# Two-layer conditioned mixer with convolution, token gating and routed sixteen-expert feed-forward

A Trainium2 kernel in raw Bass, and a series of changes to it. Each change is traced through the code, then its result is given.

Each engine runs one instruction stream, and the compute streams loop over `DEPTH` = 2 layers. The sync engine streams weights into `ring`, six slots that take 40 mixer units per layer and then three matrices for each of 16 experts. TensorE fills eight PSUM banks in rotation, while ScalarE and VectorE drain them and do the modulation, convolution, normalisation and routing. In the expert loop each expert handles 1 to 4 blocks of 64 slots, counted at run time in `blocks_i`, and every engine but GPSIMD keeps a running block number in a register. Semaphores that only count up order the engines: `unit_in` for loads, `bank_full` and `drained` for banks, and a family such as `xe_ready`, `pick_ready` and `y_ready` that is compared with the block number.

## The inputs

The reference program's inputs, by name, type and shape:

~~~text
x: float32 [1, 256, 1024]
c: float32 [1, 1024]
w_ada: float32 [2, 1024, 6144]
b_ada: float32 [2, 6144]
w_in: float32 [2, 1024, 7168]
sc_conv: float32 [2, 3, 1024]
cv_conv: float32 [2, 31, 1024]
cv_conv_b: float32 [2, 1024]
cv_ln_g: float32 [2, 1024]
cv_ln_b: float32 [2, 1024]
sg_ln_g: float32 [2, 1024]
sg_ln_b: float32 [2, 1024]
sg_w: float32 [2, 8, 128, 128]
sg_b: float32 [2, 8, 128]
w_branch: float32 [2, 3, 1024, 1024]
w_gate: float32 [2, 1024, 3, 1024]
b_gate: float32 [2, 3, 1024]
w_o: float32 [2, 1024, 1024]
ln1_g: float32 [2, 1024]
ln1_b: float32 [2, 1024]
w_router: float32 [1024, 16]
b_router: float32 [16]
w1: float32 [2, 16, 1024, 512]
w3: float32 [2, 16, 1024, 512]
w2: float32 [2, 16, 512, 1024]
ln2_g: float32 [2, 1024]
ln2_b: float32 [2, 1024]
~~~

## The kernel

This version passes the check below. Parts that the changes do not touch are left out, as marked.

~~~python
from contextlib import ExitStack
import concourse.bass as bass
from concourse import mybir
F32 = mybir.dt.float32
I32 = mybir.dt.int32
ALU = mybir.AluOpType
ACT = mybir.ActivationFunctionType
AX_X = mybir.AxisListType.X
P = 128
DEPTH = 2
D = 1024
T = 256
TT = T // P
KD = D // P
HALF = D // 2
MT = HALF // P
SC_TAPS, CV_TAPS = 3, 31
HEADS = 8
EXPERTS, GROUPS = 16, 4
PER_GROUP = EXPERTS // GROUPS
TOP_K = 2
DE = 512
KE = DE // P
BLOCK = 64
SLOTS = TOP_K * T
ALPHA = (2.0 * DEPTH) ** 0.25
LN_EPS = 1e-5
BIG = 4096.0
RING = 6
SLOT = KD * HALF
BANKS = 8
BANK = 512
SHIFT1, SCALE1, SHIFT2, SCALE2 = 0, 1, 2, 3
SC_W = 4
CV_W = SC_W + SC_TAPS
CV_B = CV_W + CV_TAPS
CV_G, CV_LB = CV_B + 1, CV_B + 2
B_GATE = CV_B + 3
N_CHAN = B_GATE + 3
ROW_SG, ROW_LN1, ROW_LN2, ROW_GATE = 0, 3, 5, 7
N_ROWS = 9
C_ID, C_PREC = 0, P
C_TRI16 = 2 * P
C_IOTA = C_TRI16 + EXPERTS * EXPERTS
N_CONST = C_IOTA + SLOTS
ADA_PARTS = [0, 0, 1, 1, 2, 2, 3, 3, 4, 4, 5, 5]
UNITS = [("ada", 0), ("ada", 1), ("ada", 2), ("ada", 3),
         ("in", 8), ("in", 6), ("in", 9), ("in", 7),
         ("in", 12), ("ada", 4), ("in", 13), ("ada", 5),
         ("in", 2), ("in", 4), ("ada", 6), ("in", 3), ("in", 5), ("ada", 7),
         ("in", 0), ("in", 1), ("ada", 8), ("in", 10), ("in", 11), ("ada", 9),
         ("gate", (0, 0)), ("gate", (0, 1)), ("ada", 10), ("branch", (0, 0)), ("branch", (0, 1)),
         ("ada", 11), ("gate", (2, 0)), ("gate", (2, 1)), ("branch", (2, 0)), ("branch", (2, 1)),
         ("gate", (1, 0)), ("gate", (1, 1)), ("branch", (1, 0)), ("branch", (1, 1)),
         ("o", 0), ("o", 1)]
UNIT = {u: i for i, u in enumerate(UNITS)}
MIX = [len(range(s, len(UNITS), RING)) for s in range(RING)]
MOE_PAIRS = EXPERTS // 2
PER_SLOT = [m + MOE_PAIRS for m in MIX]
def bank_uses():
    uses = [(("ada", i), "dve") for i in range(4)]
    uses += [(("turn1", i), "act" if i % 2 == 0 else "dve") for i in range(KD // 2)]
    drains = {"in": {8: "act", 9: "act", 6: "dve", 7: "dve", 12: "act", 13: "act", 2: "act", 3: "act",
# ... lines 64 to 78 left out
USES = bank_uses()
USE = {what: i for i, (what, _) in enumerate(USES)}
N_USES = len(USES)
N_DRAINED = {e: sum(w == e for _, w in USES) for e in ("act", "dve")}
DRAINED = {what: (e, sum(w == e for _, w in USES[:i + 1])) for i, (what, e) in enumerate(USES)}
DVE_CHAIN = 186
def build(nc, x, c_cols, w_ada, w_in, w_gate, w_branch, w_o, w1, w3, w2, w_router, b_router,
          sg_wt, chan, rows, consts, out):
    ctx = ExitStack()
    with ctx:
        def sb(name, shape, dt=F32):
            return ctx.enter_context(nc.sbuf_tensor(name, shape, dt))
        def sem(name):
            return ctx.enter_context(nc.semaphore(name))
# ... lines 93 to 96 left out
        gate_row = sb("gate_row", [P, 2, D])
        chan_sb = sb("chan_sb", [P, DEPTH, N_CHAN, KD])
        mod = sb("mod", [P, 4, KD])
        c_act = sb("c_act", [P, KD])
# ... lines 101 to 114 left out
        CV_PAD = CV_TAPS - 1
        SC_PAD = SC_TAPS - 1
# ... lines 117 to 120 left out
        def part(n):
            at[0] += n
            return shared[:, at[0] - n:at[0]]
# ... lines 124 to 141 left out
        SORTED = SLOTS + BLOCK
# ... lines 143 to 155 left out
        psum = [ctx.enter_context(nc.psum_tensor(f"bank{b}", [P, BANK], F32)) for b in range(BANKS)]
        moe_sum = [[psum[2 * n + h] for h in range(2)] for n in range(TT)]
        ps_h1, ps_h3, ps_turn, ps_y = psum[4], psum[5], psum[6], psum[7]
        params_in = sem("params_in")
        consts_ready = sem("consts_ready")
        c_ready = sem("c_ready")
        unit_in = [sem(f"unit_in{s}") for s in range(RING)]
# ... lines 163 to 173 left out
        yc_ready = sem("yc_ready")
        cv_ready, cv_centred, cv_squared, cv_normed, yb_ready = (
            sem("cv_ready"), sem("cv_centred"), sem("cv_squared"), sem("cv_normed"), sem("yb_ready"))
        merged_ready = sem("merged_ready")
        max_ready, exp_ready = sem("max_ready"), sem("exp_ready")
        mask_ready, onehot_ready, blocks_ready = sem("mask_ready"), sem("onehot_ready"), sem("blocks_ready")
        moe_zeroed, pos_step = sem("moe_zeroed"), sem("pos_step")
        xe_ready, pick_ready = sem("xe_ready"), sem("pick_ready")
        h1_ready, h3_ready, silu_ready, hid_ready = sem("h1_ready"), sem("h3_ready"), sem("silu_ready"), sem("hid_ready")
        turn_ready, turned_ready, y_ready, y_copied = sem("turn_ready"), sem("turned_ready"), sem("y_ready"), sem("y_copied")
        moe_ready, ln2_done, out_done = sem("moe_ready"), sem("ln2_done"), sem("out_done")
        passed = {e: sem(f"passed_{e}") for e in ("SP", "Pool", "DVE")}
        ada_v = w_ada.rearrange("l (k p) n -> l p k n", p=P)
        in_v = w_in.rearrange("l (k p) n -> l p k n", p=P)
        gate_v = w_gate.rearrange("l (k p) b n -> l p k b n", p=P)
        branch_v = w_branch.rearrange("l b (k p) n -> l b p k n", p=P)
        o_v = w_o.rearrange("l (k p) n -> l p k n", p=P)
        w1_v = w1.rearrange("l e (k p) f -> l e p k f", p=P)
        w3_v = w3.rearrange("l e (k p) f -> l e p k f", p=P)
        w2_v = w2.rearrange("l e (k p) n -> l e p k n", p=P)
        def slot(s, k=KD):
            return ring[:, s, :].rearrange("p (k n) -> p k n", k=k)
        def unit_dram(u, l):
            what, n = UNITS[u]
            cols = lambda i: slice(i * HALF, (i + 1) * HALF)
            if what == "ada":
                return ada_v[l][:, :, cols(n)]
            if what == "in":
                return in_v[l][:, :, cols(n)]
            if what == "gate":
                return gate_v[l][:, :, n[0], cols(n[1])]
            if what == "branch":
                return branch_v[l, n[0]][:, :, cols(n[1])]
            return o_v[l][:, :, cols(n)]
        def alone(eng):
            eng.sem_inc(passed[eng.engine.name], 1)
        def unit_loaded(eng, l, u):
            eng.wait_ge(unit_in[u % RING], 16 * (l * PER_SLOT[u % RING] + u // RING + 1))
        def unit_read(eng, l, u):
            what, n = UNITS[u]
            if what == "ada":
                eng.wait_ge(ada_ready, len(ADA_PARTS) * l + n + 1)
            else:
                filled(eng, l, (what, n, 1))
        def filled(eng, l, what):
            eng.wait_ge(bank_full, l * N_USES + USE[what] + 1)
        def after_drain(eng, l, what):
            who, n = DRAINED[what]
            eng.wait_ge(drained[who], l * N_DRAINED[who] + n)
        def bank(what):
            return psum[USE[what] % BANKS]
        block = ctx.enter_context(nc.Block())
        @block.sync
        def _(sp):
            sp.dma_start(c_act[:], c_cols).then_inc(params_in, 16)
            sp.dma_start(x_tok[:], x.rearrange("(n p) d -> p n d", p=P)).then_inc(params_in, 16)
            sp.dma_start(ident[:], consts[:, C_ID:C_ID + P]).then_inc(params_in, 16)
            sp.dma_start(chan_sb[:], chan).then_inc(params_in, 16)
            sp.dma_start(prec[:], consts[:, C_PREC:C_PREC + P]).then_inc(params_in, 16)
            sp.dma_start(router_sb[:], w_router.rearrange("(k p) e -> p k e", p=P)).then_inc(params_in, 16)
            sp.dma_start(brout_sb[:], b_router.partition_broadcast(P)).then_inc(params_in, 16)
            done = sp.alloc_register("blocks_done")
            sp.reg_mov(done, 0)
            with sp.Fori(0, DEPTH) as l:
                for u in range(len(UNITS)):
                    if u < RING:
                        sp.wait_ge(y_ready, sp.snap(done))
                    else:
                        unit_read(sp, l, u - RING)
                    alone(sp)
                    sp.dma_start(slot(u % RING), unit_dram(u, l)).then_inc(unit_in[u % RING], 16)
                def expert(e, s0, wait):
                    for i, (src, k) in enumerate(((w1_v, KD), (w3_v, KD), (w2_v, KE))):
                        wait(s0 + i)
                        alone(sp)
                        sp.dma_start(slot(s0 + i, k), src[l, e]).then_inc(unit_in[s0 + i], 16)
                for e in range(2):
                    expert(e, 3 * e, lambda s: unit_read(sp, l, max(range(s, len(UNITS), RING))))
                sp.wait_ge(blocks_ready, l + 1)
                alone(sp)
                with sp.Fori(1, MOE_PAIRS) as pair:
                    for q in range(2):
                        n = sp.value_load(blocks_i[0:1, bass.ds(2 * pair + (q - 2), 1)], min_val=1, max_val=T // BLOCK)
                        sp.reg_add(done, done, n)
                        expert(2 * pair + q, 3 * q, lambda s: sp.wait_ge(y_ready, sp.snap(done)))
                for e in (EXPERTS - 2, EXPERTS - 1):
                    n = sp.value_load(blocks_i[0:1, e:e + 1], min_val=1, max_val=T // BLOCK)
                    sp.reg_add(done, done, n)
            sp.wait_ge(ln2_done, DEPTH * TT)
            sp.dma_start(out.rearrange("(n p) d -> p n d", p=P), x_tok[:]).then_inc(out_done, 16)
            sp.wait_ge(out_done, 16)
        @block.gpsimd
        def _(pool):
            nc.gpsimd.memset(ones[:], 1.0).then_inc(consts_ready, 1)
            nc.gpsimd.memset(mean_w[:], 1.0 / D).then_inc(consts_ready, 1)
            nc.gpsimd.memset(eps[:], LN_EPS).then_inc(consts_ready, 1)
            with pool.Fori(0, DEPTH) as l:
                pool.wait_ge(ln2_done, l * TT)
                pool.dma_start(row_buf[:, 0:3, :], rows[l, ROW_SG:ROW_SG + 3].partition_broadcast(P)).then_inc(rows_in, 16)
                pool.dma_start(gate_row[:, :, :], rows[l, ROW_GATE:ROW_GATE + 2].partition_broadcast(P)).then_inc(gates_in, 16)
                pool.dma_start(sg_wm, sg_wt[l]).then_inc(sgw_in, 16)
                nc.gpsimd.memset(cv_in[:, :, 0:CV_PAD], 0.0).then_inc(pads_ready, 1)
                nc.gpsimd.memset(sc_in[:, :, 0:SC_PAD], 0.0).then_inc(pads_ready, 1)
                pool.wait_ge(sgw_in, 16 * (l + 1))
                alone(pool)
                nc.gpsimd.affine_select(out=sg_wm, in_=sg_wm, compare_op=ALU.is_ge, fill=0.0, base=0,
                                        pattern=[[0, HEADS], [1, P]], channel_multiplier=-1).then_inc(sgw_masked, 1)
                pool.wait_ge(yc_ready, (HEADS // 2) * (l + 1))
                pool.dma_start(row_buf[:, 0:2, :], rows[l, ROW_LN1:ROW_LN1 + 2].partition_broadcast(P)).then_inc(rows_in, 16)
                pool.wait_ge(ln1_done, TT * (l + 1))
                pool.dma_start(row_buf[:, 0:2, :], rows[l, ROW_LN2:ROW_LN2 + 2].partition_broadcast(P)).then_inc(rows_in, 16)
                pool.dma_start(iota, consts[:, C_IOTA:C_IOTA + SLOTS]).then_inc(moe_consts_in, 16)
                pool.dma_start(tri16, consts[:, C_TRI16:C_IOTA].rearrange("p (a b) -> p a b", a=EXPERTS)).then_inc(moe_consts_in, 16)
                nc.gpsimd.memset(sorted_ch[:, :, SLOTS:SORTED], 0.0).then_inc(moe_zeroed, 1)
                nc.gpsimd.memset(y_e, 0.0).then_inc(moe_zeroed, 1)
                nc.gpsimd.memset(turned, 0.0).then_inc(moe_zeroed, 1)
        @block.scalar
        def _(act):
            act.wait_ge(params_in, 16 * 7)
            nc.scalar.activation(c_act[:], c_act[:], ACT.Silu).then_inc(c_ready, 1)
            act.wait_ge(consts_ready, 3)
            n_blk = act.alloc_register("act_block")
            act.reg_mov(n_blk, 0)
            def turn(l, name, which, shift, scale):
                for i in range(0, KD // 2, 2):
                    filled(act, l, (name, i))
                    for j in range(2):
                        k = 2 * i + j
                        ins = nc.scalar.activation(u_ch[:, k, :], bank((name, i))[:, j * T:(j + 1) * T], ACT.Identity,
                                                   bias=mod[:, shift, k:k + 1], scale=mod[:, scale, k:k + 1])
                    ins.then_inc(drained["act"], 1)
            def pairs(l, unit, dst, func):
                for i in range(2):
                    filled(act, l, (*unit, i))
                    nc.scalar.activation(dst(i), bank((*unit, i))[:], func).then_inc(drained["act"], 1)
            def two(buf, col, i):
                k = MT * col + 2 * i
                return buf[:, k:k + 2, :].rearrange("p k t -> p (k t)")
            def gates(l, b, dst):
                for col in range(2):
                    for i in range(2):
                        filled(act, l, ("gate", (b, col), i))
                        for j in range(2):
                            k = MT * col + 2 * i + j
                            ins = nc.scalar.activation(dst[:, k, :], bank(("gate", (b, col), i))[:, j * T:(j + 1) * T],
                                                       ACT.Sigmoid, bias=chan_at(l, B_GATE + b, k))
                        ins.then_inc(drained["act"], 1)
            def chan_at(l, v, k):
                return chan_sb[:, bass.ds(l, 1), v, k:k + 1].rearrange("p a b -> p (a b)")
            def deviation(l, n):
                act.wait_ge(ln_var, 3 * l + n + 1)
                nc.scalar.activation(std[:], aggr[:, :, 1], ACT.Sqrt, bias=eps[:, 0:1]).then_inc(ln_std, 1)
            with act.Fori(0, DEPTH) as l:
                after_drain(act, l, ("ada", 3))
                turn(l, "turn1", 0, SHIFT1, SCALE1)
                pairs(l, ("in", 8), lambda i: two(glu_sig, 0, i), ACT.Sigmoid)
                pairs(l, ("in", 9), lambda i: two(glu_sig, 1, i), ACT.Sigmoid)
                for h in range(2):
# ... lines 332 to 344 left out
                after_drain(act, l, ("branch", (0, 1), 1))
                gates(l, 1, gate_a)
                act.wait_ge(cv_normed, l + 1)
                for k in range(KD):
                    ins = nc.scalar.activation(y_b[:, k, :], y_b[:, k, :], ACT.Silu, bias=chan_at(l, CV_LB, k),
                                               scale=chan_at(l, CV_G, k))
                ins.then_inc(yb_ready, 1)
                deviation(l, 1)
                turn(l, "turn2", 0, SHIFT2, SCALE2)
                act.wait_ge(max_ready, l + 1)
                nc.scalar.activation(r_small[:, 1], r_small[:, 0], ACT.Exp).then_inc(exp_ready, 1)
                for k in range(0, KD, 2):
                    filled(act, l, ("gather", k))
                    nc.scalar.activation(sorted_ch[:, k, 0:SLOTS], bank(("gather", k))[:], ACT.Identity,
                                         bias=mod[:, SHIFT2, k:k + 1],
                                         scale=mod[:, SCALE2, k:k + 1]).then_inc(drained["act"], 1)
                act.wait_ge(blocks_ready, l + 1)
                act.wait_ge(moe_zeroed, 3 * (l + 1))
                with act.Fori(0, EXPERTS) as e:
                    n = act.value_load(blocks_i[0:1, bass.ds(e, 1)], min_val=1, max_val=T // BLOCK)
                    with act.Fori(0, n):
                        b = act.snap(n_blk)
                        act.wait_ge(h1_ready, b + 1)
                        nc.scalar.activation(silu_e, ps_h1[:, 0:T], ACT.Silu).then_inc(silu_ready, 1)
                        act.wait_ge(turn_ready, b + 1)
                        nc.scalar.activation(turned, ps_turn[:], ACT.Copy).then_inc(turned_ready, 1)
                        act.wait_ge(y_ready, b + 1)
                        nc.scalar.activation(y_e, ps_y[:], ACT.Copy).then_inc(y_copied, 1)
                        act.reg_add(n_blk, n_blk, 1)
                deviation(l, 2)
        @block.vector
        def _(dve):
            v = nc.vector
            steps = [0]
            n_blk = dve.alloc_register("dve_block")
            dve.reg_mov(n_blk, 0)
            def chan_at(l, n, k):
                return chan_sb[:, bass.ds(l, 1), n, k:k + 1].rearrange("p a b -> p (a b)")
            def then(l, ins):
                steps[0] += 1
                ins.then_inc(chain, 1)
                dve.wait_ge(chain, l * DVE_CHAIN + steps[0])
            def drain(ins):
                ins.then_inc(drained["dve"], 1)
            def ada_unit(l, n):
                u = UNIT[("ada", n)]
                unit_loaded(dve, l, u)
                if n >= 2:
                    filled(dve, l, ("ada", n - 2))
                acc, w = ada_sum[:, n % 2, :], slot(u % RING)
                then(l, v.tensor_scalar(acc, w[:, 0, :], c_act[:, 0:1], None, ALU.mult))
                for k in range(1, KD - 1):
                    then(l, v.scalar_tensor_tensor(out=acc, in0=w[:, k, :], scalar=c_act[:, k:k + 1], in1=acc,
                                                   op0=ALU.mult, op1=ALU.add))
                k = KD - 1
                ins = v.scalar_tensor_tensor(out=acc, in0=w[:, k, :], scalar=c_act[:, k:k + 1], in1=acc,
                                             op0=ALU.mult, op1=ALU.add)
                ins.then_inc(ada_ready, 1)
            def ada_out(l, n):
                part, half = ADA_PARTS[n], n % 2
                ps = bank(("ada", n))
                filled(dve, l, ("ada", n))
                if part in (2, 5):
                    row = gate_row[:, part // 5, half * HALF:(half + 1) * HALF]
                    dve.wait_ge(gates_in, 16 * (l + 1))
                    drain(v.tensor_tensor(row, ps[:], row, ALU.add))
                else:
                    m = {0: SHIFT1, 1: SCALE1, 3: SHIFT2, 4: SCALE2}[part]
                    b = chan_sb[:, bass.ds(l, 1), m, half * MT:(half + 1) * MT].rearrange("p a b -> p (a b)")
                    drain(v.scalar_tensor_tensor(out=mod[:, m, half * MT:(half + 1) * MT], in0=ps[:, 0:MT],
                                                 scalar=1.0 if part in (1, 4) else 0.0, in1=b,
                                                 op0=ALU.add, op1=ALU.add))
            def turn(l, name, shift, scale):
                for i in range(1, KD // 2, 2):
                    filled(dve, l, (name, i))
                    for j in range(2):
                        k = 2 * i + j
                        ins = v.tensor_scalar(u_ch[:, k, :], bank((name, i))[:, j * T:(j + 1) * T],
                                              mod[:, scale, k:k + 1], mod[:, shift, k:k + 1], ALU.mult, ALU.add)
                    drain(ins)
# ... lines 425 to 427 left out
                def step(j, a, at):
                    k = tiles[a]
                    if isinstance(j, int) and j == 0:
                        return v.tensor_scalar(y_b[:, k, :], cv_in[:, k, 0:T], chan_at(l, CV_W, k),
                                               chan_at(l, CV_B, k), ALU.mult, ALU.add).then_inc(conv_step, 1)
                    w = chan_sb[:, bass.ds(l, 1), bass.ds(j + CV_W, 1), k:k + 1].rearrange("p a b c -> p (a b c)")
                    dve.wait_ge(conv_step, at)
                    return v.scalar_tensor_tensor(out=y_b[:, k, :], in0=cv_in[:, k, bass.ds(j, T)], scalar=w,
                                                  in1=y_b[:, k, :], op0=ALU.mult, op1=ALU.add).then_inc(conv_step, 1)
# ... lines 437 to 458 left out
            def flat(buf, col, i):
                k = MT * col + 2 * i
                return buf[:, k:k + 2, :]
            def ps2(what):
                return bank(what)[:].rearrange("p (k t) -> p k t", k=2)
            def norm_rows(l, n, buf, row_in, signal, gain=0):
                alone(dve)
                for t in range(TT):
                    ins = v.bn_aggr(aggr[:, t, :], stats[:, t].rearrange("p h s -> p (h s)"))
# ... lines 468 to 476 left out
            def residual(l, ps, gate, t, h):
                xs = x_tok[:, t, h * HALF:(h + 1) * HALF]
                v.tensor_tensor(tmp[:, 0, :], ps[:], gate_row[:, gate, h * HALF:(h + 1) * HALF], ALU.mult).then_inc(chain, 1)
                steps[0] += 1
                dve.wait_ge(chain, l * DVE_CHAIN + steps[0])
                then(l, v.scalar_tensor_tensor(out=xs, in0=xs, scalar=ALPHA, in1=tmp[:, 0, :],
                                               op0=ALU.mult, op1=ALU.add))
                return v.bn_stats(stats[:, t, h, :], xs)
            dve.wait_ge(params_in, 16 * 7)
            dve.wait_ge(c_ready, 1)
            with dve.Fori(0, DEPTH) as l:
# ... lines 488 to 594 left out
                def small(i):
                    return r_small[:, i]
                def groups(a):
                    return a.rearrange("p n (g e) -> p (n g) e", g=GROUPS)
                def over(ap, dim, shape):
                    return ap.unsqueeze(dim).broadcast_to(shape)
# ... lines 601 to 613 left out
                def beaten(src, rows_n, out_ap, gt, eq):
                    four = [P, rows_n, PER_GROUP, PER_GROUP]
                    other, own = src.unsqueeze(2).broadcast_to(four), src.unsqueeze(3).broadcast_to(four)
                    tri = tri16[:, 0:PER_GROUP, 0:PER_GROUP]
                    n = rows_n * PER_GROUP * PER_GROUP
                    g4 = r_wide[:, gt, 0:n].rearrange("p (r a b) -> p r a b", r=rows_n, a=PER_GROUP)
                    e4 = r_wide[:, eq, 0:n].rearrange("p (r a b) -> p r a b", r=rows_n, a=PER_GROUP)
                    then(l, v.tensor_tensor(g4, other, own, ALU.is_gt))
                    then(l, v.tensor_tensor(e4, other, own, ALU.is_equal))
                    then(l, v.tensor_tensor(e4, e4, tri.unsqueeze(1).broadcast_to(four), ALU.mult))
                    then(l, v.tensor_tensor(g4, g4, e4, ALU.add))
                    then(l, v.tensor_reduce(out_ap, g4, AX_X, ALU.add))
# ... lines 626 to 658 left out
                then(l, v.tensor_tensor(hi, hi, small(MASK), ALU.mult))
                then(l, v.tensor_reduce(red[:, 0, 12:12 + TT], hi, AX_X, ALU.max))
                then(l, v.tensor_scalar(red[:, 0, 12:12 + TT], red[:, 0, 12:12 + TT], -1.0, None, ALU.add))
                for t in range(TT):
                    then(l, v.tensor_scalar(onehot[:, t, :], iota, red[:, 0, 10 + t:11 + t], None, ALU.is_equal))
                    v.scalar_tensor_tensor(out=onehot[:, t, :], in0=iota, scalar=red[:, 0, 12 + t:13 + t], in1=onehot[:, t, :],
                                           op0=ALU.is_equal, op1=ALU.add).then_inc(onehot_ready, 1)
                nb = r_small[:, W0 + 5, 0]
                then(l, v.tensor_scalar(nb, count, float(BLOCK), 1.0, ALU.is_gt, ALU.add))
                for i in range(2, T // BLOCK):
                    then(l, v.scalar_tensor_tensor(out=nb, in0=count, scalar=float(i * BLOCK), in1=nb,
                                                   op0=ALU.is_gt, op1=ALU.add))
                v.tensor_copy(start_i[:], start[0:1, :])
                v.tensor_copy(blocks_i[:], nb[0:1, :]).then_inc(blocks_ready, 1)
                then(l, v.scalar_tensor_tensor(out=small(POS), in0=small(PREF), scalar=1.0, in1=small(MASK),
                                               op0=ALU.add, op1=ALU.mult))
                v.tensor_scalar(small(POS), small(POS), -1.0, None, ALU.add).then_inc(pos_step, 1)
                for k in range(1, KD, 2):
                    filled(dve, l, ("gather", k))
                    drain(v.tensor_scalar(sorted_ch[:, k, 0:SLOTS], bank(("gather", k))[:], mod[:, SCALE2, k:k + 1],
                                          mod[:, SHIFT2, k:k + 1], ALU.mult, ALU.add))
                dve.wait_ge(drained["dve"], (l + 1) * N_DRAINED["dve"])
                after_drain(dve, l, ("gather", KD - 2))
                dve.wait_ge(moe_zeroed, 3 * (l + 1))
                dve.wait_ge(blocks_ready, l + 1)
                alone(dve)
                with dve.Fori(0, EXPERTS) as e:
                    n = dve.value_load(blocks_i[0:1, bass.ds(e, 1)], min_val=1, max_val=T // BLOCK)
                    first = dve.value_load(start_i[0:1, bass.ds(e, 1)], min_val=0, max_val=SLOTS)
                    with dve.Fori(0, n) as i:
                        b = dve.snap(n_blk)
                        dve.wait_ge(h3_ready, b)
                        at_s = nc.s_assert_within(first + i * BLOCK, 0, SLOTS)
                        v.tensor_copy(xe, sorted_ch[:, :, bass.ds(at_s, BLOCK)]).then_inc(xe_ready, 1)
                        dve.wait_ge(turn_ready, b)
                        dve.wait_ge(pos_step, b + (l + 1))
                        for t in range(TT):
                            pos_c = small(POS)[:, t, bass.ds(e, 1)]
                            g_c = small(G)[:, t, bass.ds(e, 1)]
                            ins = v.tensor_scalar(pick[:, t], iota[:, 0:BLOCK].unsqueeze(1).broadcast_to([P, 2, BLOCK]),
                                                  pos_c, g_c, ALU.is_equal, ALU.mult)
                        ins.then_inc(pick_ready, 1)
                        dve.wait_ge(pick_ready, b + 1)
                        col = small(POS)[:, :, bass.ds(e, 1)]
                        v.tensor_scalar(col, col, -float(BLOCK), None, ALU.add).then_inc(pos_step, 1)
                        dve.wait_ge(silu_ready, b + 1)
                        dve.wait_ge(h3_ready, b + 1)
                        v.tensor_tensor(hid, ps_h3[:, 0:T], silu_e, ALU.mult).then_inc(hid_ready, 1)
                        dve.reg_add(n_blk, n_blk, 1)
                dve.wait_ge(moe_ready, l + 1)
                for h in range(2):
                    for t in range(TT):
                        ins = residual(l, moe_sum[t][h], 1, t, h)
                then(l, ins)
                norm_rows(l, 2, x_tok, 48 * l + 48, ln2_done)
                assert steps[0] == DVE_CHAIN, steps[0]
        @block.tensor
        def _(pe):
            mm = nc.tensor.matmul
            n_blk = pe.alloc_register("pe_block")
            pe.reg_mov(n_blk, 0)
            def open_bank(l, what):
                i = USE[what]
                if i >= BANKS:
                    after_drain(pe, l, USES[i - BANKS][0])
                return psum[i % BANKS]
            def fill(what, ins):
                ins.then_inc(bank_full, 1)
            def ada(l, n):
                ps = open_bank(l, ("ada", n))
                pe.wait_ge(ada_ready, len(ADA_PARTS) * l + n + 1)
                acc = ada_sum[:, n % 2, :]
                if ADA_PARTS[n] in (2, 5):
                    ins = mm(ps[:], ones[:], acc, start=True, stop=True)
                else:
                    for m in range(MT):
                        ins = mm(ps[:, m:m + 1], acc[:, m * P:(m + 1) * P], ones[:, 0:1], start=True, stop=True)
                fill(("ada", n), ins)
            def channel_major(l, unit, src):
                u = UNIT[unit]
                unit_loaded(pe, l, u)
                w = slot(u % RING)
                for i in range(2):
                    ps = open_bank(l, (*unit, i))
                    for j in range(2):
                        m = 2 * i + j
                        for k in range(KD):
                            ins = mm(ps[:, j * T:(j + 1) * T], w[:, k, m * P:(m + 1) * P], src[:, k, :],
                                     start=(k == 0), stop=(k == KD - 1))
                    fill((*unit, i), ins)
            def token_major(l, unit, src):
                u = UNIT[unit]
                unit_loaded(pe, l, u)
                w = slot(u % RING)
                for t in range(TT):
                    ps = open_bank(l, (*unit, t))
                    for k in range(KD):
                        ins = mm(ps[:], src[:, k, t * P:(t + 1) * P], w[:, k, :], start=(k == 0), stop=(k == KD - 1))
                    fill((*unit, t), ins)
            def turn(l, name):
                for i in range(KD // 2):
                    ps = open_bank(l, (name, i))
                    for j in range(2):
                        for t in range(TT):
                            ins = nc.tensor.transpose(ps[:, j * T + t * P:j * T + (t + 1) * P],
                                                      x_tok[:, t, (2 * i + j) * P:(2 * i + j + 1) * P], ident[:])
                    fill((name, i), ins)
                after_drain(pe, l, (name, KD // 2 - 2))
                after_drain(pe, l, (name, KD // 2 - 1))
            pe.wait_ge(consts_ready, 3)
            pe.wait_ge(params_in, 16 * 7)
            with pe.Fori(0, DEPTH) as l:
                pe.wait_ge(ln2_done, l * TT)
                for n in range(4):
                    ada(l, n)
                turn(l, "turn1")
                for what, n in UNITS[4:]:
                    if (what, n) == ("gate", (0, 0)):
                        pe.wait_ge(sgv_ready, TT * (l + 1))
                        pe.wait_ge(sgw_masked, l + 1)
                        for i in range(HEADS // 2):
                            ps = open_bank(l, ("mix", i))
                            for j in range(2):
                                h = 2 * i + j
                                for t in range(TT):
                                    ins = mm(ps[:, j * T + t * P:j * T + (t + 1) * P], sg_v[:, t, h * P:(h + 1) * P],
                                             sg_wm[:, h, :], start=True, stop=True)
                            fill(("mix", i), ins)
                    if (what, n) == ("gate", (1, 0)):
                        ps = open_bank(l, ("mean", 0))
                        pe.wait_ge(conv_step, (l + 1) * KD * CV_TAPS)
                        for k in range(KD):
                            ins = mm(ps[:, 0:T], mean_w[:], y_b[:, k, :], start=(k == 0), stop=(k == KD - 1))
                        fill(("mean", 0), ins)
                        ps = open_bank(l, ("var", 0))
                        pe.wait_ge(cv_squared, l + 1)
                        for k in range(KD):
                            ins = mm(ps[:, 0:T], mean_w[:], cv_sq[:, k, :], start=(k == 0), stop=(k == KD - 1))
                        fill(("var", 0), ins)
                    if what == "ada":
                        ada(l, n)
                    elif what == "in":
                        (token_major if n >= 12 else channel_major)(l, (what, n), u_ch)
                    elif what == "gate":
                        channel_major(l, (what, n), u_ch)
                    elif what == "branch":
                        if n == (0, 0):
                            after_drain(pe, l, ("in", 1, 1))
# ... lines 807 to 844 left out
                def combine(last=False):
                    for t in range(TT):
                        for h in range(2):
                            rows_h = slice(h * BLOCK, (h + 1) * BLOCK)
                            ins = mm(moe_sum[t][h][:], turned[rows_h, 2 * P + t * P:2 * P + (t + 1) * P], y_e[rows_h, :],
                                     start=False, stop=last, skip_group_check=True)
                    return ins
                def expert(l, pair, q):
                    s0 = 3 * q
                    e = 2 * pair + q
                    for i in range(3):
                        s = s0 + i
                        pe.wait_ge(unit_in[s], 16 * (l * PER_SLOT[s] + pair + (MIX[s] + 1)))
                    n = pe.value_load(blocks_i[0:1, bass.ds(e, 1)], min_val=1, max_val=T // BLOCK)
                    with pe.Fori(0, n):
                        b = pe.snap(n_blk)
                        pe.wait_ge(xe_ready, b + 1)
                        for s, ps, ready in ((s0, ps_h1, h1_ready), (s0 + 1, ps_h3, h3_ready)):
                            w = slot(s)
                            for k in range(KD):
                                for h in range(2):
                                    ins = mm(ps[h * BLOCK:(h + 1) * BLOCK, 0:T], xe[:, k, :], w[:, k, h * T:(h + 1) * T],
                                             start=(k == 0), stop=(k == KD - 1))
                            ins.then_inc(ready, 1)
                        pe.wait_ge(y_copied, b)
                        combine()
                        pe.wait_ge(pick_ready, b + 1)
                        for t in range(TT):
                            nc.tensor.transpose(ps_turn[:, 2 * P + t * P:2 * P + (t + 1) * P],
                                                pick[:, t].rearrange("p d s -> p (d s)"), ident[:])
                        pe.wait_ge(hid_ready, b + 1)
                        for c in range(2):
                            ins = nc.tensor.transpose(ps_turn[:, c * P:(c + 1) * P], hid[:, c * P:(c + 1) * P], ident[:])
                        ins.then_inc(turn_ready, 1)
                        pe.wait_ge(turned_ready, b + 1)
                        w = slot(s0 + 2, KE)
                        for f in range(KE):
                            half, c = f // 2, f % 2
                            for h in range(2):
                                ins = mm(ps_y[h * BLOCK:(h + 1) * BLOCK, :],
                                         turned[:, c * P + half * BLOCK:c * P + (half + 1) * BLOCK],
                                         w[:, f, h * HALF:(h + 1) * HALF], start=(f == 0), stop=(f == KE - 1))
                        ins.then_inc(y_ready, 1)
                        pe.reg_add(n_blk, n_blk, 1)
                with pe.Fori(0, MOE_PAIRS) as pair:
                    for q in range(2):
                        expert(l, pair, q)
                pe.wait_ge(y_copied, pe.snap(n_blk))
                combine(True).then_inc(moe_ready, 1)
def kernel(x, c, w_ada, b_ada, w_in, sc_conv, cv_conv, cv_conv_b, cv_ln_g, cv_ln_b, sg_ln_g, sg_ln_b,
# ... lines 895 to 899 left out
    def cols(a):
        return a.reshape(DEPTH, -1, KD, P).transpose(3, 0, 1, 2)
    ada = b_ada.reshape(DEPTH, 6, D)
    chan = np.concatenate([cols(ada[:, [0, 1, 3, 4]]), cols(sc_conv), cols(cv_conv), cols(cv_conv_b),
                           cols(cv_ln_g), cols(cv_ln_b), cols(b_gate)], axis=2)
    rows = np.stack([sg_ln_g, sg_ln_b, sg_b.reshape(DEPTH, D), ln1_g, ln1_b, ln2_g, ln2_b, ada[:, 2], ada[:, 5]], axis=1)
    i = np.arange(P)
    e = np.arange(EXPERTS)
# ... lines 908 to 919 left out
    for name, a in arrays.items():
        a = np.ascontiguousarray(a)
        feed[f"in_{name}"] = a
        args.append(nc.dram_tensor(f"in_{name}", a.shape, mybir.dt.from_np(a.dtype), kind="ExternalInput").ap())
    args.append(nc.dram_tensor("out_x", (T, D), F32, kind="ExternalOutput").ap())
# ... lines 925 to 928 left out
~~~

## The check

Each version is built for the chip and then run in the instruction-level simulator with its race detector on. The run must end, and the outputs must be finite and agree with the reference within bounds. A version can fail by a data race (a PSUM bank conflict among them), a semaphore race, a deadlock, NaN or inf, wrong values, a read of memory that it has not written, or a refusal by the build. The simulator fills memory that was never written with NaN and refuses most reads of bytes that still belong to an earlier tile.

## Change 1, to the kernel above

~~~diff
--- before.py
+++ after.py
@@ -25,6 +25,7 @@
 SLOTS = TOP_K * T
 ALPHA = (2.0 * DEPTH) ** 0.25
 LN_EPS = 1e-5
+PRIMED = 1
 BIG = 4096.0
 RING = 6
 SLOT = KD * HALF
@@ -268,7 +269,7 @@
             nc.gpsimd.memset(mean_w[:], 1.0 / D).then_inc(consts_ready, 1)
             nc.gpsimd.memset(eps[:], LN_EPS).then_inc(consts_ready, 1)
             with pool.Fori(0, DEPTH) as l:
-                pool.wait_ge(ln2_done, l * TT)
+                pool.wait_ge(ln2_done, l * TT + PRIMED)
                 pool.dma_start(row_buf[:, 0:3, :], rows[l, ROW_SG:ROW_SG + 3].partition_broadcast(P)).then_inc(rows_in, 16)
                 pool.dma_start(gate_row[:, :, :], rows[l, ROW_GATE:ROW_GATE + 2].partition_broadcast(P)).then_inc(gates_in, 16)
                 pool.dma_start(sg_wm, sg_wt[l]).then_inc(sgw_in, 16)
@@ -293,7 +294,10 @@
             nc.scalar.activation(c_act[:], c_act[:], ACT.Silu).then_inc(c_ready, 1)
             act.wait_ge(consts_ready, 3)
             n_blk = act.alloc_register("act_block")
-            act.reg_mov(n_blk, 0)
+            act.reg_mov(n_blk, PRIMED)
+            act.sem_inc(silu_ready, PRIMED)
+            act.sem_inc(turned_ready, PRIMED)
+            act.sem_inc(y_copied, PRIMED)
             def turn(l, name, which, shift, scale):
                 for i in range(0, KD // 2, 2):
                     filled(act, l, (name, i))
@@ -377,7 +381,11 @@
             v = nc.vector
             steps = [0]
             n_blk = dve.alloc_register("dve_block")
-            dve.reg_mov(n_blk, 0)
+            dve.reg_mov(n_blk, PRIMED)
+            dve.sem_inc(xe_ready, PRIMED)
+            dve.sem_inc(pick_ready, PRIMED)
+            dve.sem_inc(hid_ready, PRIMED)
+            dve.sem_inc(ln2_done, PRIMED)
             def chan_at(l, n, k):
                 return chan_sb[:, bass.ds(l, 1), n, k:k + 1].rearrange("p a b -> p (a b)")
             def then(l, ins):
@@ -691,7 +699,7 @@
                         at_s = nc.s_assert_within(first + i * BLOCK, 0, SLOTS)
                         v.tensor_copy(xe, sorted_ch[:, :, bass.ds(at_s, BLOCK)]).then_inc(xe_ready, 1)
                         dve.wait_ge(turn_ready, b)
-                        dve.wait_ge(pos_step, b + (l + 1))
+                        dve.wait_ge(pos_step, b + l)
                         for t in range(TT):
                             pos_c = small(POS)[:, t, bass.ds(e, 1)]
                             g_c = small(G)[:, t, bass.ds(e, 1)]
@@ -716,7 +724,11 @@
         def _(pe):
             mm = nc.tensor.matmul
             n_blk = pe.alloc_register("pe_block")
-            pe.reg_mov(n_blk, 0)
+            pe.reg_mov(n_blk, PRIMED)
+            pe.sem_inc(h1_ready, PRIMED)
+            pe.sem_inc(h3_ready, PRIMED)
+            pe.sem_inc(turn_ready, PRIMED)
+            pe.sem_inc(y_ready, PRIMED)
             def open_bank(l, what):
                 i = USE[what]
                 if i >= BANKS:
@@ -768,7 +780,7 @@
             pe.wait_ge(consts_ready, 3)
             pe.wait_ge(params_in, 16 * 7)
             with pe.Fori(0, DEPTH) as l:
-                pe.wait_ge(ln2_done, l * TT)
+                pe.wait_ge(ln2_done, l * TT + PRIMED)
                 for n in range(4):
                     ada(l, n)
                 turn(l, "turn1")
~~~

The change starts the MoE block semaphores, the block registers of three engines and `ln2_done` at `PRIMED`, and rewrites several waits to match. Two things are to be checked: whether the sync engine's waits on `y_ready` against `done` hold each `ring` slot until its last matmul has read it, and whether its final wait on `ln2_done` covers the last write of `x_tok`.

At `pair` 1, `q` 0 of layer 0 the sync engine loads expert 0's block count n, and `sp.reg_add(done, done, n)` makes `done` 0 + n. `y_ready` already holds 1 from `pe.sem_inc(y_ready, PRIMED)` and gains 1 per block, so `sp.wait_ge(y_ready, sp.snap(done))` passes after n - 1 blocks of expert 0.

With n = 1 it passes before any block. The earlier `unit_read` for slot 0 covers only `MIX[0]` = 7 loads, `unit_in` at 112; expert 0's `w1` load, which brings 128, is covered by nothing. Expert 2's `w1` DMA then writes slot 0 of `ring` unordered against it, since the Trainium skill's page "DMA: Bandwidth & Descriptors" says one queue does not order two DMAs. With n above 1 it overwrites weights the last block still reads.

`ln2_done` ends at 1 + 2 * 2 = 5 while the final wait asks for 4, so `x_tok` is read one signal early. That second fault lies behind both layers; `ring` breaks in layer 0.

Verdict: it fails with a data race.

Result: the version failed with a data race.

~~~text
RaceCondition: Single-core race (core 0)
WRITE(ring) without proper synchronization with prior op WRITE(ring) that updates unit_in0 to 128, but this WRITE only waited on unit_in0 >= 112. Both are SDMA packets (numbered per (queue, engine) ring, over the whole run, in the order their producers registered them): prior is packets on HWDGE queue of SP (qSPDynamicHW) engines 0,1,2,3,4,5,6,7,8,9,10,11,12,13,14,15 (#47 on engine 0); current is packets on HWDGE queue of SP (qSPDynamicHW) engines 0,1,2,3,4,5,6,7,8,9,10,11,12,13,14,15 (#53 on engine 0): same ring (engine 0), but no packet from #47 up to (not including) #53 carries DMB or WB, a [cut]
[cut]
~~~

## Change 2, to the kernel above

~~~diff
--- before.py
+++ after.py
@@ -206,7 +206,7 @@
                 return branch_v[l, n[0]][:, :, cols(n[1])]
             return o_v[l][:, :, cols(n)]
         def alone(eng):
-            eng.sem_inc(passed[eng.engine.name], 1)
+            eng.wait_ge(consts_ready, 3)
         def unit_loaded(eng, l, u):
             eng.wait_ge(unit_in[u % RING], 16 * (l * PER_SLOT[u % RING] + u // RING + 1))
         def unit_read(eng, l, u):
~~~

The change makes `alone` wait for `consts_ready` to reach 3 where it used to increment the engine's own `passed` semaphore. Two things are to be checked: whether the wait written before each `alone` still holds back the DMA, register load or compute instruction after it, and whether `consts_ready` reaches 3 without needing progress from an engine that is waiting in `alone`.

`alone` follows `unit_read` or the `y_ready` wait and precedes each weight `dma_start`. It also stands between the sync and vector engines' `blocks_ready` waits and their loops that call `value_load`, between `pool.wait_ge(sgw_in, 16 * (l + 1))` and `affine_select`, and ahead of `bn_aggr` in `norm_rows`. None of those waits is edited. A wait stops its own engine's stream, and a DMA's wait is taken on the issuing sequencer before dispatch. `eng.wait_ge(consts_ready, 3)` now comes behind the first wait in the same stream, so the instruction after the pair needs both counts. Each guard keeps its full strength, and no printed line waits on `passed`, which is no longer incremented.

`consts_ready` gets 1 from each of the memsets of `ones`, `mean_w` and `eps`, which makes 3. They are the first three instructions of the GPSIMD stream, with no wait ahead of them and no input buffer. `alone(pool)` stands later, inside `pool.Fori`, behind those memsets. The sync and vector engines contribute nothing to the count, so an engine that waits in `alone` holds up none of its three increments, and the wait ends.

Verdict: it passes the check.

Result: the version passed the check.

## Change 3, to the kernel above

~~~diff
--- before.py
+++ after.py
@@ -25,6 +25,7 @@
 SLOTS = TOP_K * T
 ALPHA = (2.0 * DEPTH) ** 0.25
 LN_EPS = 1e-5
+PRIMED = 1
 BIG = 4096.0
 RING = 6
 SLOT = KD * HALF
@@ -233,7 +234,7 @@
             sp.dma_start(router_sb[:], w_router.rearrange("(k p) e -> p k e", p=P)).then_inc(params_in, 16)
             sp.dma_start(brout_sb[:], b_router.partition_broadcast(P)).then_inc(params_in, 16)
             done = sp.alloc_register("blocks_done")
-            sp.reg_mov(done, 0)
+            sp.reg_mov(done, PRIMED)
             with sp.Fori(0, DEPTH) as l:
                 for u in range(len(UNITS)):
                     if u < RING:
@@ -268,7 +269,7 @@
             nc.gpsimd.memset(mean_w[:], 1.0 / D).then_inc(consts_ready, 1)
             nc.gpsimd.memset(eps[:], LN_EPS).then_inc(consts_ready, 1)
             with pool.Fori(0, DEPTH) as l:
-                pool.wait_ge(ln2_done, l * TT)
+                pool.wait_ge(ln2_done, l * TT + PRIMED)
                 pool.dma_start(row_buf[:, 0:3, :], rows[l, ROW_SG:ROW_SG + 3].partition_broadcast(P)).then_inc(rows_in, 16)
                 pool.dma_start(gate_row[:, :, :], rows[l, ROW_GATE:ROW_GATE + 2].partition_broadcast(P)).then_inc(gates_in, 16)
                 pool.dma_start(sg_wm, sg_wt[l]).then_inc(sgw_in, 16)
@@ -293,7 +294,10 @@
             nc.scalar.activation(c_act[:], c_act[:], ACT.Silu).then_inc(c_ready, 1)
             act.wait_ge(consts_ready, 3)
             n_blk = act.alloc_register("act_block")
-            act.reg_mov(n_blk, 0)
+            act.reg_mov(n_blk, PRIMED)
+            act.sem_inc(silu_ready, PRIMED)
+            act.sem_inc(turned_ready, PRIMED)
+            act.sem_inc(y_copied, PRIMED)
             def turn(l, name, which, shift, scale):
                 for i in range(0, KD // 2, 2):
                     filled(act, l, (name, i))
@@ -377,7 +381,11 @@
             v = nc.vector
             steps = [0]
             n_blk = dve.alloc_register("dve_block")
-            dve.reg_mov(n_blk, 0)
+            dve.reg_mov(n_blk, PRIMED)
+            dve.sem_inc(xe_ready, PRIMED)
+            dve.sem_inc(pick_ready, PRIMED)
+            dve.sem_inc(hid_ready, PRIMED)
+            dve.sem_inc(ln2_done, PRIMED)
             def chan_at(l, n, k):
                 return chan_sb[:, bass.ds(l, 1), n, k:k + 1].rearrange("p a b -> p (a b)")
             def then(l, ins):
@@ -691,7 +699,7 @@
                         at_s = nc.s_assert_within(first + i * BLOCK, 0, SLOTS)
                         v.tensor_copy(xe, sorted_ch[:, :, bass.ds(at_s, BLOCK)]).then_inc(xe_ready, 1)
                         dve.wait_ge(turn_ready, b)
-                        dve.wait_ge(pos_step, b + (l + 1))
+                        dve.wait_ge(pos_step, b + l)
                         for t in range(TT):
                             pos_c = small(POS)[:, t, bass.ds(e, 1)]
                             g_c = small(G)[:, t, bass.ds(e, 1)]
@@ -716,7 +724,11 @@
         def _(pe):
             mm = nc.tensor.matmul
             n_blk = pe.alloc_register("pe_block")
-            pe.reg_mov(n_blk, 0)
+            pe.reg_mov(n_blk, PRIMED)
+            pe.sem_inc(h1_ready, PRIMED)
+            pe.sem_inc(h3_ready, PRIMED)
+            pe.sem_inc(turn_ready, PRIMED)
+            pe.sem_inc(y_ready, PRIMED)
             def open_bank(l, what):
                 i = USE[what]
                 if i >= BANKS:
@@ -768,7 +780,7 @@
             pe.wait_ge(consts_ready, 3)
             pe.wait_ge(params_in, 16 * 7)
             with pe.Fori(0, DEPTH) as l:
-                pe.wait_ge(ln2_done, l * TT)
+                pe.wait_ge(ln2_done, l * TT + PRIMED)
                 for n in range(4):
                     ada(l, n)
                 turn(l, "turn1")
~~~

The change starts the MoE block semaphores, `ln2_done`, the block registers of three engines and the sync engine's `done` at `PRIMED`, and rewrites several waits to match. Two things are to be checked: whether the wait on `pos_step` for `b + l` still covers the latest write of `small(POS)`, and whether the wait on `ln2_done` before the output DMA covers the last write of `x_tok`.

`pos_step` is not primed: it gains one per layer ahead of the expert loop and one per subtraction. The vector engine's `n_blk` starts at 1, so b is 1 plus the blocks already done. Before block b of layer l the writes of `small(POS)` that signal `pos_step` number l + 1 plus b - 1, which is b + l. `dve.wait_ge(pos_step, b + l)` asks for all of them, the latest included, so this place holds.

`ln2_done` starts at 1 through `dve.sem_inc(ln2_done, PRIMED)` and gains `TT` = 2 per layer from `norm_rows(l, 2, x_tok, 48 * l + 48, ln2_done)`; the GPSIMD and TensorE waits become `l * TT + PRIMED` to match. The end value is 1 + 2 * 2 = 5. The sync engine still has `sp.wait_ge(ln2_done, DEPTH * TT)`, which is 4, and 4 is reached after both signals of layer 0 and the first of layer 1. The second token tile of `x_tok` is then still being normalised on the vector engine. The output DMA reads all of `x_tok[:]`, so it races with those writes.

Verdict: it fails with a data race.

Result: the version failed with a data race.

~~~text
RaceCondition: Single-core race (core 0)
READ(x_tok) without proper synchronization with prior op WRITE(x_tok) which is DVE instruction #1255, but this READ is only synchronized with DVE instructions through #1254. The current op is SDMA packets on HWDGE queue of SP (qSPDynamicHW) engines 0,1,2,3,4,5,6,7,8,9,10,11,12,13,14,15 (#183 on engine 0).
Prior Instruction I-3562 : DVE TensorScalarPtr out=[dt.float32@x_tok_set+1024:[[2048, 128], [1, 1024]]] in=[dt.float32@x_tok_set+1024:[[2048, 128], [1, 1024]], dt.float32@aggr_set+2:[[4, 128], [1, 1]], dt.float32@rstd_set+1:[[2, 128], [1, 1]]] op0=AluOpType.subtract reverse0=False op1=AluOpType.mult reverse1=False apply_transpose=False is_tensor_scalar_addr=False is_scalar_tensor_tensor=False is_tensor_tensor_scan=False negate_second_output=False  update:S[chain]++1
[cut]
~~~

## Change 4, to the kernel above

~~~diff
--- before.py
+++ after.py
@@ -691,7 +691,7 @@
                         at_s = nc.s_assert_within(first + i * BLOCK, 0, SLOTS)
                         v.tensor_copy(xe, sorted_ch[:, :, bass.ds(at_s, BLOCK)]).then_inc(xe_ready, 1)
                         dve.wait_ge(turn_ready, b)
-                        dve.wait_ge(pos_step, b + (l + 1))
+                        dve.wait_ge(pos_step, b + l)
                         for t in range(TT):
                             pos_c = small(POS)[:, t, bass.ds(e, 1)]
                             g_c = small(G)[:, t, bass.ds(e, 1)]
~~~

The change lowers by one the count of `pos_step` for which the vector engine waits before it computes `pick` in each block. Two things are to be checked: whether a layer's first block reads `small(POS)` only after the write that precedes the expert loop has landed, and whether a second block of one expert reads it only after the previous block's subtraction has landed.

`v.tensor_scalar(small(POS), small(POS), -1.0, None, ALU.add).then_inc(pos_step, 1)` brings the count to b + l + 1 at a layer's first block, so `dve.wait_ge(pos_step, b + l)` passes without it; in layer 0 it asks for 0. Behind that write the same engine issues four gather drains, k = 1, 3, 5 and 7. Ahead of the expert loop `dve.wait_ge(drained["dve"], (l + 1) * N_DRAINED["dve"])` demands every drain of the layer. The Trainium skill's page "PSUM — Partial Sum Buffer" calls the VectorE queue strict FIFO, so the write ahead of those drains has landed before the first block reads.

Within one expert, the subtraction of block b is followed on the vector engine by the `hid` product, which signals `hid_ready`. TensorE passes `pe.wait_ge(hid_ready, b + 1)` before the transposes of `hid`, and the last of these signals `turn_ready`. The next block's `dve.wait_ge(turn_ready, b)`, with b one higher, asks for that signal. The product is then complete, and so is the subtraction ahead of it in the FIFO.

Verdict: it passes the check.

Result: the version passed the check.
